# A change to a kernel

A Trainium2 kernel in raw Bass. Each change is traced through the code before it is run; then its result is given, and at the end why.

## The inputs

From the reference program:

~~~python
D_MODEL = 1024
BATCH = 1
SEQ = 256
DEPTH = 1
DEC_BATCH = 8
DEC_SEQ = 4
PAST_LEN = 1024
PAGE_SIZE = 128
ATT_HEAD_DIM = 64
ATT_WIDTH = D_MODEL // 2
ATT_HEADS = ATT_WIDTH // ATT_HEAD_DIM
DILATIONS = ((128, 1), (512, 4), (2048, 16))
MAX_WINDOW = 2048
ATT_BLOCK = 128
ROPE_DIM = ATT_HEAD_DIM // 4
ROPE_THETA = 500000.0
SSM_HEAD_DIM = 64
SSM_WIDTH = D_MODEL - ATT_WIDTH
SSM_HEADS = SSM_WIDTH // SSM_HEAD_DIM
SSM_GROUPS = 2
SSM_STATE = 128
CONV_WIDTH = 4
CONV_CH = SSM_WIDTH + 2 * SSM_GROUPS * SSM_STATE
SSM_CHUNK = 128
MIX_WIDTH = ATT_WIDTH + SSM_WIDTH
IN_WIDTH = 3 * ATT_WIDTH + SSM_WIDTH + SSM_HEADS + CONV_CH
N_MEM = 256
MEM_HEADS = 4
MEM_HEAD_DIM = 128
MEM_WIDTH = MEM_HEADS * MEM_HEAD_DIM
N_EXPERTS = 32
TOP_K = 4
D_FF = D_MODEL
SWIGLU_LIMIT = 7.0
SWIGLU_ALPHA = 1.702
MOE_BLOCK = 128
NORM_EPS = 1e-6
kernel_name = 'hymba_dilated_ssd_moe_decode_step'
~~~

The reference program's inputs, by name, type and shape:

~~~text
x_prompt: float32 [1, 256, 1024]
x_sample: float32 [8, 4, 1024]
cache_win_k: float32 [1, 8, 1024, 8, 64]
cache_win_v: float32 [1, 8, 1024, 8, 64]
state_conv: float32 [1, 8, 3, 1024]
state_ssm: float32 [1, 8, 8, 64, 128]
cache_mem_k: float32 [1, 8, 256, 4, 128]
cache_mem_v: float32 [1, 8, 256, 4, 128]
mem_prompt: float32 [1, 256, 1024]
norm_mix: float32 [1, 1024]
w_in: float32 [1, 1024, 3080]
q_gain: float32 [1, 64]
k_gain: float32 [1, 64]
conv_w: float32 [1, 4, 1024]
conv_b: float32 [1, 1024]
dt_bias: float32 [1, 8]
a_log: float32 [1, 8]
d_skip: float32 [1, 8]
ssm_out_gain: float32 [1, 512]
w_out: float32 [1, 1024, 1024]
norm_mem: float32 [1, 1024]
mem_in_gain: float32 [1, 1024]
w_mem_q: float32 [1, 1024, 512]
w_mem_k: float32 [1, 1024, 512]
w_mem_v: float32 [1, 1024, 512]
mem_q_gain: float32 [1, 128]
mem_k_gain: float32 [1, 128]
w_mem_o: float32 [1, 512, 1024]
norm_ffn: float32 [1, 1024]
w_router: float32 [1, 1024, 32]
b_router: float32 [1, 32]
w_gate_up: float32 [1, 32, 1024, 2048]
b_gate_up: float32 [1, 32, 2048]
w_down: float32 [1, 32, 1024, 1024]
b_down: float32 [1, 32, 1024]
~~~

## The kernel

This version passes the check below. Parts that the changes do not touch are left out, as marked.

~~~python
from contextlib import ExitStack
import concourse.bass as bass
import concourse.mybir as mybir
import numpy as np
F32 = mybir.dt.float32
I32 = mybir.dt.int32
U32 = mybir.dt.uint32
ALU = mybir.AluOpType
ACT = mybir.ActivationFunctionType
AX = mybir.AxisListType
P = 128
D = 1024
KT = D // P
SEQ = 256
NB = 8
NS = 4
NTS = NB * NS
PAST = 1024
NTOK = SEQ + NTS
ROWS = [P, P, NTS]
COL0 = [0, P, 2 * P]
AH, DH = 8, 64
SH, NST = 8, 128
MH, MD, NM = 4, 128, 256
NE, FF = 32, 1024
TOPK = 4
EPS = 1e-6
SLOTS = 64
# ... lines 29 to 74 left out
    step = row % NS
# ... lines 76 to 79 left out
        nk = np.arange(NTS)
# ... lines 81 to 106 left out
def build(nc, a, o, until=99):
# ... lines 108 to 111 left out
    with ExitStack() as ctx:
# ... lines 113 to 115 left out
        def sem(name):
            if name not in sems:
                sems[name] = ctx.enter_context(nc.semaphore(name))
            return sems[name]
        ring = sb("ring", [P, RING, UNIT])
        X = sb("X", [P, 3, D])
# ... lines 122 to 129 left out
        npass_i = sb("npass_i", [P, 1], I32)
        AR = 18800
        arena = sb("arena", [P, AR])
        PS = ctx.enter_context(nc.psum_tensor("PS", [P, 8, 512], F32))
        def cst(n):
            r, c, w = const_at[n]
            return CN[0:r, c:c + w]
        def rowp(n, rows=P):
            c, w = row_at[n]
            return RP[0:rows, c:c + w]
# ... lines 140 to 142 left out
        def ar(at, *dims):
            n = int(np.prod(dims))
            assert at + n <= AR, (at, dims)
            v = arena[:, at:at + n]
            if len(dims) == 1:
                return v
            names = "abcde"[:len(dims)]
            return v.rearrange("p (" + " ".join(names) + ") -> p " + " ".join(names),
                               **{names[i]: dims[i] for i in range(len(dims))})
# ... lines 152 to 167 left out
        ident = cst("ident")
        XN = ar(0, 3, D)
        hT = ar(3072, KT, NTOK)
# ... lines 171 to 180 left out
        UT = ar(16496, 8, NTOK)
        SC = ar(17000, D)
        QB = ar(0, 4, NB, NTS)
# ... lines 184 to 186 left out
        SCO = [ar(5376, 8, P), ar(3200, 8, SEQ)]
        PT = ar(13528, 2, 8, P)
        XB = ar(11008, 3, 768)
        XD = ar(1152, 3, 512)
        XDE = ar(2688, 3, 512)
        HT0 = ar(4224, 512)
        CM = ar(4736, 2, NB, NTS)
        SEG = ar(5376, SH, P)
# ... lines 195 to 200 left out
        BNM = ar(16496, 2, NB, P)
# ... lines 202 to 204 left out
        HMT = ar(5376, KT, NM)
# ... lines 206 to 208 left out
        MQ = ar(10496, 3, MH, MD)
        QMT = ar(12032, MH, NTOK)
        QMB = ar(13184, MH, NB, 32)
        SMM = ar(14208, MH, NM)
# ... lines 213 to 215 left out
        MP = ar(16256, 2, D)
# ... lines 217 to 219 left out
        BD = ar(7424, D)
# ... lines 221 to 225 left out
        SELW = ar(10464, 3, 2, SLOTS)
# ... lines 227 to 230 left out
        EROW = ar(12896, SLOTS)
        POSM = ar(12960, NE + 1, 3)
        GW = ar(13060, NE + 1, 3)
# ... lines 234 to 240 stand in the diff
        DTR = sm(56, 3, SH)
        DTA = sm(80, 3, SH)
        DTV = sm(104, 3, SH)
        ACU = sm(128, 3, SH)
# ... lines 245 to 251 left out
        NMX = sm(296, 3, 8)
        DEN = sm(320, 3, 8)
# ... lines 254 to 257 left out
        CNT = sm(428, 4)
# ... lines 259 to 263 left out
        def _(pe):
            mm = nc.tensor.matmul
            def transpose_rows(src, tiles, n0, free=None):
                for t in tiles:
                    pe.wait_ge(sem("rows_normed"), n0 + t + 1)
                    n = ROWS[t]
                    for k in range(KT):
                        bank, col = (2 * t + k // 4, k % 4 * P) if t < 2 else (4, k * n)
# ... lines 272 to 274 left out
            def loaded(name):
                u = U[name]
                pe.wait_ge(sem(f"slot{u % RING}_loaded"), 16 * slot_loads(u + 1, u % RING))
# ... lines 278 to 390 left out
            for p in range(4):
                last = mm(PS[:, 0, 64 + 8 * p:72 + 8 * p],
                          DREP[0:NTS, 2 * p:2 * p + 2, :].rearrange("p h d -> p (h d)"), cst("bsel"),
                          start=True, stop=True)
            last.then_inc(sem("cumulated"), 1)
# ... lines 396 to 407 stand in the diff
                if t:
# ... lines 409 to 418 left out
                for half in range(2):
# ... lines 420 to 431 stand in the diff
                        last = mm(PS[:, 7, g * 256:(g + 1) * 256], UT[:, 6 + g, P:2 * P],
                                  HT0[:, g * 256:(g + 1) * 256], start=True, stop=True)
                    last.then_inc(sem("y_carried_ready"), 1)
                if t == 2:
                    pe.wait_ge(sem("h0t_kept"), NB)
                    pe.wait_ge(sem("cm_ready"), 1)
                    for g in range(2):
                        for b in range(NB):
# ... lines 440 to 454 stand in the diff
            pe.wait_ge(sem("bnm_ready"), 1)
# ... lines 456 to 493 left out
                        pe.wait_ge(sem("y_kept"), 3)
# ... lines 495 to 534 left out
            def project_rows(lhs, nk, w_of, sem_out):
                for t in range(2):
                    for half in range(2):
                        w = w_of(half)
                        for k in range(nk):
                            last = mm(PS[:, 2 * t + half, :], lhs[:, k, t * P:(t + 1) * P], w(k),
# ... lines 541 to 554 stand in the diff
            for t in range(2):
                pe.wait_ge(sem("rows_normed"), 3 + t + 1)
# ... lines 557 to 581 left out
            for t in range(2):
# ... lines 583 to 598 stand in the diff
                for h in range(MH):
                    last = nc.tensor.transpose(PS[:, 3 + t, h * n:(h + 1) * n], MQ[0:n, t, h, :], ident[0:n, 0:n])
# ... lines 601 to 623 left out
            for g in range(2):
# ... lines 625 to 659 left out
                for h in range(MH):
                    last = mm(PS[:, 4, h * NTS + 16 * g:h * NTS + 16 * g + 16], MOM[:, h * P:(h + 1) * P],
# ... lines 662 to 673 stand in the diff
            for t in range(3):
                for k in range(KT):
                    last = mm(PS[0:ROWS[t], 5, t * NE:(t + 1) * NE], hT[:, k, COL0[t]:COL0[t] + ROWS[t]], WR[:, k, :],
# ... lines 677 to 679 left out
            for t in range(3):
                n = ROWS[t]
                for s in range(t + 1):
                    m = ROWS[s]
                    lhs = (cst("strict") if s == t else cst("ones"))[0:m, 0:n]
                    mm(PS[0:n, 6, t * NE:(t + 1) * NE], lhs, MSK[0:m, s, :], start=s == 0, stop=s == t)
            for s in range(3):
# ... lines 687 to 706 stand in the diff
                for k in range(KT):
                    for t in range(3):
                        m = ROWS[t]
                        last = mm(PS[:, 2, k * SLOTS:(k + 1) * SLOTS], XN[0:m, t, k * P:(k + 1) * P],
                                  SEL[0:m, t, :], start=t == 0, stop=t == 2)
                last.then_inc(sem("gathered"), 1)
            def scatter(n, t):
                pe.wait_ge(sem("scatter_added"), n + 1)
                for half in range(2):
                    r = slice(64 * half, 64 * half + 64)
                    last = mm(PS[:, 6 + half, :], SW[r, t * P:(t + 1) * P], YB[r, :],
                              start=True, stop=True)
                last.then_inc(sem("scattered"), 1)
            npass = pe.value_load(npass_i[0:1, 0:1], min_val=1, max_val=NPASS_MAX)
            with pe.Fori(0, npass) as r:
                pe.wait_ge(sem("sw_cleared"), r + 1)
                gather(r * (NE + 1))
                with pe.Fori(0, NE) as e:
                    it = r * NE + e
# ... lines 726 to 728 left out
                    pe.wait_ge(sem("act_ready"), it + 1)
# ... lines 730 to 734 left out
                    for k in range(KT):
                        j = k // 2
                        if k % 2 == 0:
                            pe.wait_ge(sem(f"slot{j}_loaded"), 16 * slot_loads(front, j) + 16 + it * 16)
# ... lines 739 to 746 left out
                    pe.wait_ge(sem("y_rows_ready"), it + 1)
# ... lines 748 to 753 stand in the diff
                    last.then_inc(sem("act_turned"), 1)
                    scatter(3 * q + 1, 1)
                    pe.wait_ge(sem("at_ready"), it + 1)
                    for k in range(KT):
                        j = 4 + k // 4
                        if k % 4 == 0:
                            pe.wait_ge(sem(f"slot{j}_loaded"), 16 * slot_loads(front, j) + 16 + it * 16)
                        if k == 4:
                            scatter(3 * q + 2, 2)
                        w = slot(j, 4, D)
# ... lines 764 to 770 stand in the diff
                    pe.wait_ge(sem("selw_ready"), it + 1)
                    for t in range(3):
                        n = ROWS[t]
                        last = nc.tensor.transpose(PS[:, 3, COL0[t]:COL0[t] + n],
                                                   SELW[0:n, t].rearrange("p a s -> p (a s)"), ident[0:n, 0:n])
                    last.then_inc(sem("sw_turned"), 1)
# ... lines 777 to 781 left out
        def _(dve):
            v = nc.vector
            own, roots = [0], [0]
            def step(ins):
                own[0] += 1
                ins.then_inc(sem("dve_steps"), 1)
            def settle():
                dve.wait_ge(sem("dve_steps"), own[0])
            def bc(ap, axis, n):
                ap = ap.unsqueeze(axis)
                shape = list(ap.shape)
                shape[axis] = n
                return ap.to_broadcast(shape)
            def inverse_root(dst):
                roots[0] += 1
# ... lines 797 to 812 stand in the diff
                    dve.wait_ge(sem("rows_turned"), n0 + t + 1)
                    for b in range(2):
                        src = (PS[:, 2 * t + b, :] if t < 2 else PS[:, 4, 4 * b * n:4 * (b + 1) * n])
                        src = src.rearrange("p (k n) -> p k n", k=4)
                        dst = hT[:, 4 * b:4 * b + 4, COL0[t]:COL0[t] + n]
                        if gain is None:
                            ins = v.tensor_copy(dst, src)
                        else:
                            ins = v.tensor_tensor(dst, src, bc(colp(gain)[:, 4 * b:4 * b + 4], 2, n), ALU.mult)
                        if b:
                            ins.then_inc(sem("cols_ready"), 1)
# ... lines 824 to 832 left out
            def rope(x, n, heads, cos, sin, scratch):
# ... lines 834 to 843 left out
                return v.tensor_tensor(x2, t[2], t[3], ALU.add)
            step(v.memset(SSQ, 1.0))
            dve.wait_ge(sem("dve_steps"), 1)
# ... lines 847 to 853 stand in the diff
                dve.wait_ge(sem("proj_kept"), 3 + t)
                x = QK[:, t].rearrange("p j h d -> p (j h) d")
                head_norm(x, P, 2 * AH, DH, None, QSC)
# ... lines 857 to 954 left out
            for t in range(3):
# ... lines 956 to 961 left out
                dve.wait_ge(sem("y_within_ready"), t)
                seg = SEG[0:n, :, 0:n].rearrange("p (a h) q -> p a h q", a=2)
                src = PS[0:n, 4:6, 0:4 * n].rearrange("p a (h q) -> p a h q", h=4)
# ... lines 965 to 971 left out
                v.tensor_tensor(seg, seg, bc(STM[0:n, :, 0:n], 2, 4), ALU.mult).then_inc(sem("decay_ready"), 1)
# ... lines 973 to 986 left out
                dve.wait_ge(sem("y_within_ready"), t + 1)
                v.tensor_tensor(y, y, PS[0:n, 6, :], ALU.add).then_inc(sem("y_kept"), 1)
                dve.wait_ge(sem("y_kept"), t + 1)
                dve.wait_ge(sem("z_silu_ready"), t + 1)
                v.tensor_tensor(y, y, Z[0:n, t, :], ALU.mult).then_inc(sem("y_gated"), 1)
                if t < 2:
                    dve.wait_ge(sem("chunk_state_ready"), t + 1)
                    if t == 1:
# ... lines 995 to 1003 stand in the diff
            for n in range(8):
# ... lines 1005 to 1007 left out
                v.tensor_tensor(dst, dst, PS[:, 4 + n % 2, :].rearrange("p (b n) -> p b n", b=4),
                                ALU.add).then_inc(sem("h_updated"), 1)
# ... lines 1010 to 1021 left out
            for g in range(2):
# ... lines 1023 to 1027 left out
                v.tensor_tensor(SS[:, 640:672], PS[:, 7, P:P + NTS], cst(f"bias_new{g}"),
                                ALU.add).then_inc(sem("scores_s_kept"), 1)
# ... lines 1030 to 1038 left out
                step(v.tensor_scalar(HD, cst("head8"), RDEN[:, 2, g:g + 1], None, ALU.mult))
                settle()
                dve.wait_ge(sem("att_rows_ready"), g + 1)
# ... lines 1042 to 1066 stand in the diff
                    ins = v.tensor_tensor(HMT[:, 4 * b:4 * b + 4, t * P:(t + 1) * P],
                                          PS[:, 5 + b, :].rearrange("p (k n) -> p k n", k=4),
                                          bc(colp("mem_in_gain")[:, 4 * b:4 * b + 4], 2, P), ALU.mult)
                ins.then_inc(sem("hm_kept"), 1)
            dve.wait_ge(sem("mkv_kept"), 2)
# ... lines 1072 to 1078 stand in the diff
                dve.wait_ge(sem("mq_kept"), t + 1)
                head_norm(MQ[0:n, t], n, MH, MD, None, SMM[:, :, 0:MD])
                v.tensor_tensor(MQ[0:n, t], MQ[0:n, t], bc(rowp("mem_q_gain", n), 1, MH),
# ... lines 1082 to 1087 left out
            for i in range(2):
# ... lines 1089 to 1091 left out
                b0 = (6, 0)[i]
# ... lines 1093 to 1097 left out
            for g in range(2):
# ... lines 1099 to 1107 left out
                if g:
                    dve.wait_ge(sem("mo_ready"), 3)
# ... lines 1110 to 1117 stand in the diff
            step(v.memset(GW, 0.0))
            dve.wait_ge(sem("logits_ready"), 1)
# ... lines 1120 to 1143 left out
            v.tensor_reduce(MSK, OH4.rearrange("p t j e -> p t e j"), AX.X, ALU.add).then_inc(sem("routed"), 1)
# ... lines 1145 to 1147 left out
            v.tensor_reduce(GW[:, 0:NE, :].rearrange("p e t -> p t e"), OH4.rearrange("p t j e -> p t e j"), AX.X,
                            ALU.add).then_inc(sem("gw_ready"), 1)
            dve.wait_ge(sem("ranks_ready"), 1)
            pos = POSM[:, 0:NE, :].rearrange("p e t -> p t e")
# ... lines 1152 to 1158 stand in the diff
            settle()
            step(v.tensor_reduce(NPF, TS[:, 0:NPASS_MAX - 1], AX.X, ALU.add))
            settle()
            v.tensor_scalar(npass_i[:, 0:1], NPF, 1.0, None, ALU.add).then_inc(sem("npass_ready"), 1)
# ... lines 1163 to 1182 stand in the diff
                v.tensor_scalar(EROW[0:NE, :], cst("ones")[0:NE, 0:SLOTS], erow_of[0:NE, bass.ds(e, 1)], None,
                                ALU.mult).then_inc(sem("erow_ready"), 1)
            erow_of = CN[:, const_at["ident"][1]:const_at["ident"][1] + P]
            dve.wait_ge(sem("npass_ready"), 1)
            npass = dve.value_load(npass_i[0:1, 0:1], min_val=1, max_val=NPASS_MAX)
# ... lines 1188 to 1206 stand in the diff
                    v.tensor_scalar(U1, gu[:, :, :, 1], 7.0, -7.0, ALU.min, ALU.max).then_inc(sem("up_ready"), 1)
                    dve.wait_ge(sem("sigmoid_ready"), it + 1)
                    v.tensor_tensor(SG, SG, G1, ALU.mult).then_inc(sem("gated"), 1)
                    dve.wait_ge(sem("gated"), it + 1)
# ... lines 1211 to 1220 stand in the diff
                for t in range(3):
                    n = ROWS[t]
# ... lines 1223 to 1229 stand in the diff
            v.memset(OH4[:, 0, 0, 0:1], 0.0).then_inc(sem("x_final"), 1)
        @block.scalar
        def _(act):
            s = nc.scalar
            heads_rooted = [0]
            def root(dst, sums, width):
                s.activation(dst, sums, ACT.Sqrt, scale=1.0 / width, bias=cst("eps")[0:dst.shape[0], :]
                             ).then_inc(sem("roots_ready"), 1)
            def root_heads(rows, heads, width):
# ... lines 1239 to 1251 stand in the diff
                             accum_out=SSQ[0:n, t:t + 1]).then_inc(sem("y_squared"), 1)
# ... lines 1253 to 1259 stand in the diff
            act.wait_ge(sem("params_loaded"), 32)
            act.wait_ge(sem("small_cleared"), 1)
            s.activation(AEX, rowp("a_log"), ACT.Exp)
            for i in range(8):
# ... lines 1264 to 1267 left out
                s.copy(dst, PS[:, i, :]).then_inc(sem("proj_kept"), 1)
# ... lines 1269 to 1274 left out
            for m in range(8):
                bank = (2 + m) % 8
# ... lines 1277 to 1310 left out
            for i in range(2):
                nk = (i + 1) * P
                act.wait_ge(sem("max_ready"), i + 1)
                for h in range(8):
                    ins = s.activation(SCO[i][:, h, :], SCO[i][:, h, :], ACT.Exp, bias=NMX[:, i, h:h + 1],
# ... lines 1316 to 1325 left out
            for i in range(2):
                act.wait_ge(sem("probs_turned"), i + 1)
                banks = (2, 3, 5, 6)
                for j in range(i + 1):
                    for c in range(2):
                        ins = s.copy(PT[:, j, 4 * c:4 * c + 4, :],
                                     PS[:, banks[2 * j + c], :].rearrange("p (h q) -> p h q", h=4))
                ins.then_inc(sem("probs_kept"), 1)
# ... lines 1334 to 1340 left out
            s.activation(DECS, PS[:, 0, 64:96].rearrange("p (c b) -> p c b", c=4),
# ... lines 1342 to 1352 stand in the diff
                    act.wait_ge(sem("y_gated"), t)
# ... lines 1354 to 1359 left out
            s.copy(HOUT, PS[:, 2, :].rearrange("p (c n) -> p c n", c=4)).then_inc(sem("state_rows_kept"), 1)
            act.wait_ge(sem("h_added"), 8)
            for g in range(2):
# ... lines 1363 to 1368 left out
                s.activation(SS, SS, ACT.Exp, bias=NMX[:, 2, g:g + 1], scale=DH ** -0.5,
                             accum_out=DEN[:, 2, g:g + 1]).then_inc(sem("exp_ready"), 1)
                act.wait_ge(sem("probs_turned"), 3 + g)
                s.copy(PTS[:, 0:4, :], PS[:, 3, :].rearrange("p (j r) -> p j r", j=4))
                s.copy(PTS[:, 4, :], PS[:, 4, 0:P]).then_inc(sem("probs_s_kept"), 1)
                s.copy(PTS[0:NTS, 5, :], PS[0:NTS, 4, P:2 * P]).then_inc(sem("probs_s_kept"), 1)
            act.wait_ge(sem("att_s_ready"), 2)
# ... lines 1376 to 1390 stand in the diff
                       PS[:, 6 + t, :].rearrange("p (h n) -> p h n", h=MH)).then_inc(sem("mk_turned_kept"), 1)
# ... lines 1392 to 1398 stand in the diff
                act.wait_ge(sem("mq_turned"), t + 1)
                s.copy(QMT[:, :, t * P:(t + 1) * P],
# ... lines 1401 to 1407 left out
            for i in range(2):
# ... lines 1409 to 1411 left out
                for h in range(MH):
                    ins = s.activation(SMM[:, h, :], PS[:, (6, 0)[i] + h // 2, h % 2 * 256:(h % 2 + 1) * 256], ACT.Exp,
# ... lines 1414 to 1422 left out
            for g in range(2):
# ... lines 1424 to 1429 left out
                s.activation(SS2, PS[:, 6, 0:NM], ACT.Exp, bias=NMX[:, 0, 4 + g:5 + g], scale=MD ** -0.5,
                             accum_out=DEN[:, 0, 4 + g:5 + g]).then_inc(sem("exp_ready"), 1)
                act.wait_ge(sem("probs_turned"), 7 + g)
                s.copy(PTM[:, 0, 0:2, :], PS[:, 7, 0:256].rearrange("p (j r) -> p j r", j=2)
# ... lines 1434 to 1448 stand in the diff
            with act.Fori(0, npass) as r:
                keep_gathered(r * (NE + 1))
                with act.Fori(0, NE) as e:
                    it = r * NE + e
                    q = r * (NE + 1) + e
                    act.wait_ge(sem("gate_ready"), it + 1)
                    s.activation(SG, G1, ACT.Sigmoid, scale=1.702).then_inc(sem("sigmoid_ready"), 1)
                    keep_gathered(q + 1)
                    act.wait_ge(sem("act_turned"), it + 1)
# ... lines 1458 to 1464 stand in the diff
            g_ = nc.gpsimd
            def bc(ap, axis, n):
                ap = ap.unsqueeze(axis)
                shape = list(ap.shape)
                shape[axis] = n
                return ap.to_broadcast(shape)
# ... lines 1471 to 1511 left out
                    pool.wait_ge(sem("h0_turned"), NB)
# ... lines 1513 to 1548 left out
        def _(sp):
# ... lines 1550 to 1594 left out
            for u, name in enumerate(UNITS):
# ... lines 1596 to 1599 left out
                if name.startswith("mem"):
                    i = int(name[3:])
                    M = slot(name, 2, 4, MH * MD)
                    for j, kv in enumerate("kv"):
                        src = a["cache_mem_" + kv][0, 2 * i:2 * i + 2].rearrange("b (t p) h d -> p (b t) (h d)", p=P)
# ... lines 1605 to 1615 left out
            def load_expert(j, e):
                src = gu[e, j] if j < 4 else dn[e, j - 4]
                dst = slot(j, 2, 2 * FF) if j < 4 else slot(j, 4, D)
                if not isinstance(e, int):
                    src = (gu[bass.ds(e, 1), j] if j < 4 else dn[bass.ds(e, 1), j - 4]).rearrange("a p t n -> (a p) t n")
                sp.dma_start(dst, src).then_inc(sem(f"slot{j}_loaded"), 16)
            base = len(UNITS) - RING
            for j in range(RING):
# ... lines 1624 to 1626 left out
                sp.wait_ge(sem(freed[name][0]), freed[name][1])
                load_expert(j, 0)
            def next_expert(used, e):
                for j in range(RING):
                    if j == 3:
                        sp.wait_ge(sem("gate_up_ready"), used + 1)
                    elif j == 5:
                        sp.wait_ge(sem("down_ready"), used + 1)
                    else:
                        sp.wait_ge(sem("expert_units_used"), 4 * used + (j + 1 if j < 3 else 4))
                    load_expert(j, e)
            with sp.Fori(1, NE) as e:
                next_expert(e - 1, e)
            npass = sp.value_load(npass_i[0:1, 0:1], min_val=1, max_val=NPASS_MAX)
            with sp.If(npass > 1):
                with sp.Fori(1, npass) as r:
                    with sp.Fori(0, NE) as e:
                        next_expert(r * NE + e - 1, e)
            sp.wait_ge(sem("x_final"), 1)
            sp.dma_start(o["y_prompt"][0].rearrange("(t p) d -> p t d", p=P), X[:, 0:2, :]).then_inc(sem("rows_stored"), 16)
            sp.dma_start(o["y_sample"].rearrange("b t d -> (b t) d"), X[0:NTS, 2, :]).then_inc(sem("rows_stored"), 16)
            sp.wait_ge(sem("rows_stored"), 32)
            sp.wait_ge(sem("prompt_state_stored"), 16)
            sp.wait_ge(sem("window_stored"), 64)
            sp.wait_ge(sem("conv_stored"), 32)
            sp.wait_ge(sem("states_stored"), 16)
            sp.wait_ge(sem("mem_stored"), 32)
# ... lines 1654 to 1687 left out
~~~

## The check

Each version is built for the chip and then run in the instruction-level simulator with its race detector on. The run must end, and the outputs must be finite and agree with the reference within bounds. A version can fail by a data race, a semaphore race, a deadlock, NaN or inf, wrong values, a read of memory that it has not written, or a refusal by the build. The simulator fills memory that was never written with NaN and refuses most reads of bytes that still belong to an earlier tile.

## Change 1, to the kernel above

~~~diff
--- before.py
+++ after.py
@@ -234,7 +234,6 @@
         MSK = ar(13160, 3, NE)
         LG = ar(13256, 3, NE)
         OH4 = ar(13352, 3, TOPK, NE)
-        GWT = ar(13736, NTOK)
         SSQ = sm(0, 3)
         RS = sm(3, 3)
         SSH = sm(8, 48)
@@ -396,12 +395,13 @@
             loaded("h0")
             pe.wait_ge(sem("probs_kept"), 2)
             H0 = slot("h0", NB, 4, NST)
-            for b in range(NB):
-                if b >= 2:
-                    pe.wait_ge(sem("h0t_kept"), b - 1)
-                for p in range(4):
-                    last = nc.tensor.transpose(PS[:, 1 + b % 2, p * P:(p + 1) * P], H0[:, b, p, :], ident)
-                last.then_inc(sem("h0_turned"), 1)
+            def turn_states(b0, b1):
+                for b in range(b0, b1):
+                    if b >= 2:
+                        pe.wait_ge(sem("h0t_kept"), b - 1)
+                    for p in range(4):
+                        last = nc.tensor.transpose(PS[:, 1 + b % 2, p * P:(p + 1) * P], H0[:, b, p, :], ident)
+                    last.then_inc(sem("h0_turned"), 1)
             H0T = slot("scratch", NB, 512)
             for t in range(3):
                 n = ROWS[t]
@@ -420,12 +420,10 @@
                     last = mm(PS[0:n, 4 + half, 0:4 * n], cst("ones")[0:n, 0:n],
                               DTRI[0:n, 4 * half:4 * half + 4, 0:n], start=True, stop=True)
                 last.then_inc(sem("arow_ready"), 1)
-                pe.wait_ge(sem("decay_ready"), t + 1)
-                pe.wait_ge(sem("y_kept"), t)
-                for h in range(SH):
-                    last = mm(PS[0:n, 6, h * DH:(h + 1) * DH], SEG[0:n, h, 0:n], XD[0:n, t, h * DH:(h + 1) * DH],
-                              start=True, stop=True)
-                last.then_inc(sem("y_within_ready"), 1)
+                if t < 2:
+                    turn_states(4 * t, 4 * t + 4)
+                if t:
+                    pe.wait_ge(sem("y_kept"), t)
                 if t == 1:
                     pe.wait_ge(sem("state_ready"), 1)
                     for g in range(2):
@@ -440,15 +438,20 @@
                             last = mm(PS[0:NTS, 7, g * 256:(g + 1) * 256], CM[:, g, b, :],
                                       H0T[:, b, g * 256:(g + 1) * 256], start=b == 0, stop=b == NB - 1)
                     last.then_inc(sem("y_carried_ready"), 1)
+                pe.wait_ge(sem("decay_ready"), t + 1)
+                for h in range(SH):
+                    last = mm(PS[0:n, 6, h * DH:(h + 1) * DH], SEG[0:n, h, 0:n], XD[0:n, t, h * DH:(h + 1) * DH],
+                              start=True, stop=True)
+                last.then_inc(sem("y_within_ready"), 1)
                 if t < 2:
                     pe.wait_ge(sem("xde_ready"), 1)
-                    pe.wait_ge(sem("h0t_kept"), NB)
                     pe.wait_ge(sem("state_ready"), t)
                     for g in range(2):
-                        last = mm(PS[:, 1, g * 256:(g + 1) * 256], XB[:, t, 512 + g * P:512 + (g + 1) * P],
+                        last = mm(PS[:, 0, g * 256:(g + 1) * 256], XB[:, t, 512 + g * P:512 + (g + 1) * P],
                                   XDE[:, t, g * 256:(g + 1) * 256], start=True, stop=True)
                     last.then_inc(sem("chunk_state_ready"), 1)
             pe.wait_ge(sem("state_ready"), 2)
+            pe.wait_ge(sem("h0t_kept"), NB)
             for p in range(4):
                 last = nc.tensor.transpose(PS[:, 2, p * P:(p + 1) * P], HT0[:, p * P:(p + 1) * P], ident)
             last.then_inc(sem("state_rows_ready"), 1)
@@ -541,14 +544,16 @@
                                       start=k == 0, stop=k == nk - 1)
                         last.then_inc(sem(sem_out), 1)
                 for k in range(nk):
-                    for half in range(2):
-                        last = mm(PS[32 * half:32 * half + 32, 4, :], lhs[:, k, SEQ:NTOK], w_of(half)(k),
-                                  start=k == 0, stop=k == nk - 1, tile_position=(0, 32 * half))
+                    for c in range(4):
+                        last = mm(PS[32 * c:32 * c + 32, 4, 0:256], lhs[:, k, SEQ:NTOK],
+                                  w_of(c // 2)(k)[:, c % 2 * 256:(c % 2 + 1) * 256],
+                                  start=k == 0, stop=k == nk - 1, tile_position=(0, 32 * c))
                 last.then_inc(sem(sem_out), 1)
             def wout(half):
-                loaded(f"wout{half}")
                 w = slot(f"wout{half}", KT, 512)
                 return lambda k: w[:, k, :]
+            loaded("wout0")
+            loaded("wout1")
             pe.wait_ge(sem("mix_ready"), 1)
             pe.wait_ge(sem("y_turned_kept"), 3)
             project_rows(mixT, 8, wout, "mixed_ready")
@@ -583,16 +588,21 @@
                 for h in range(MH):
                     last = nc.tensor.transpose(PS[:, 6 + t, h * P:(h + 1) * P], MK[:, t, h, :], ident)
                 last.then_inc(sem("mk_turned"), 1)
-            pe.wait_ge(sem("residual_ready"), 1)
+            pe.wait_ge(sem("residual_ready"), 3)
             transpose_rows(XN, (0, 1, 2), 5)
             pe.wait_ge(sem("cols_ready"), 6)
             loaded("wmq")
             w = slot("wmq", KT, 512)
-            for t in range(3):
+            for t in range(2):
                 for k in range(KT):
-                    last = mm(PS[0:ROWS[t], t, :], hT[:, k, COL0[t]:COL0[t] + ROWS[t]], w[:, k, :],
+                    last = mm(PS[:, t, :], hT[:, k, COL0[t]:COL0[t] + ROWS[t]], w[:, k, :],
                               start=k == 0, stop=k == KT - 1)
                 last.then_inc(sem("mq_ready"), 1)
+            for k in range(KT):
+                for h in range(MH):
+                    last = mm(PS[32 * h:32 * h + 32, 2, 0:MD], hT[:, k, SEQ:NTOK], w[:, k, h * MD:(h + 1) * MD],
+                              start=k == 0, stop=k == KT - 1, tile_position=(0, 32 * h))
+            last.then_inc(sem("mq_ready"), 1)
             for t in range(3):
                 n = ROWS[t]
                 pe.wait_ge(sem("mq_normed"), t + 1)
@@ -662,12 +672,12 @@
                               cst("token16"), start=True, stop=True)
                 last.then_inc(sem("mo_ready"), 1)
             def wmo(half):
-                loaded("wmo")
                 w = slot("wmo", MH, D)
                 return lambda k: w[:, k, half * 512:(half + 1) * 512]
             pe.wait_ge(sem("mo_kept"), 3)
+            loaded("wmo")
             project_rows(OT, MH, wmo, "mixed_ready")
-            pe.wait_ge(sem("residual_ready"), 2)
+            pe.wait_ge(sem("residual_ready"), 6)
             transpose_rows(XN, (0, 1, 2), 8)
             pe.wait_ge(sem("cols_ready"), 9)
             pe.wait_ge(sem("router_loaded"), 16)
@@ -687,20 +697,7 @@
                 m = ROWS[s]
                 last = mm(PS[:, 6, 96:128], cst("ones")[0:m, :], MSK[0:m, s, :], start=s == 0, stop=s == 2)
             last.then_inc(sem("ranks_ready"), 1)
-            pe.wait_ge(sem("gw_ready"), 1)
-            for t in range(3):
-                n = ROWS[t]
-                last = nc.tensor.transpose(PS[0:NE, 7, COL0[t]:COL0[t] + n], GW[0:n, 0:NE, t], ident[0:n, 0:n])
-            last.then_inc(sem("sw_turned"), 1)
-            pe.wait_ge(sem("gwt_kept"), 1)
             pe.wait_ge(sem("expert_biases_loaded"), 32)
-            for t in range(3):
-                for half in range(2):
-                    bank = 2 * t + half
-                    last = mm(PS[0:ROWS[t], bank, :], GWT[0:NE, COL0[t]:COL0[t] + ROWS[t]],
-                              BD[0:NE, half * 512:(half + 1) * 512], start=True, stop=True)
-            last.then_inc(sem("gathered"), 1)
-            pe.wait_ge(sem("scatter_added"), 1)
             front = len(UNITS)
             def gather(n):
                 pe.wait_ge(sem("sel_ready"), n + 1)
@@ -748,6 +745,9 @@
                     pe.wait_ge(sem("sw_ready"), it + 1)
                     scatter(3 * q, 0)
                     gather(q + 1)
+                    for half in range(2):
+                        mm(PS[64 * half:64 * half + 64, 5, :], EROW[0:NE, :], BD[0:NE, half * 512:(half + 1) * 512],
+                           start=True, stop=False, tile_position=(0, 64 * half))
                     pe.wait_ge(sem("act_ready"), it + 2)
                     for c in range(4):
                         last = nc.tensor.transpose(PS[:, 4, c * P:(c + 1) * P], AC[:, c * P:(c + 1) * P], ident)
@@ -764,7 +764,7 @@
                         for half in range(2):
                             last = mm(PS[64 * half:64 * half + 64, 5, :], AT[:, k % 4, 64 * (k // 4):64 * (k // 4) + 64],
                                       w[:, k % 4, half * 512:(half + 1) * 512],
-                                      start=k == 0, stop=k == KT - 1, tile_position=(0, 64 * half))
+                                      start=False, stop=k == KT - 1, tile_position=(0, 64 * half))
                         if k == 3:
                             last.then_inc(sem("expert_units_used"), 1)
                     last.then_inc(sem("down_ready"), 1)
@@ -797,16 +797,15 @@
                 dve.wait_ge(sem("roots_ready"), roots[0])
                 step(v.reciprocal(dst, dst))
                 settle()
-            def norm_rows(src, tiles, gain=None):
-                inverse_root(RS[:, 0:len(tiles)])
-                for t in tiles:
-                    n = ROWS[t]
-                    if gain is None:
-                        ins = v.tensor_scalar(XN[0:n, t, :], src[0:n, t, :], RS[0:n, t:t + 1], None, ALU.mult)
-                    else:
-                        ins = v.scalar_tensor_tensor(XN[0:n, t, :], src[0:n, t, :], RS[0:n, t:t + 1], gain[0:n],
-                                                     ALU.mult, ALU.mult)
-                    ins.then_inc(sem("rows_normed"), 1)
+            def norm_rows(src, t, gain=None):
+                n = ROWS[t]
+                inverse_root(RS[0:n, t:t + 1])
+                if gain is None:
+                    ins = v.tensor_scalar(XN[0:n, t, :], src[0:n, t, :], RS[0:n, t:t + 1], None, ALU.mult)
+                else:
+                    ins = v.scalar_tensor_tensor(XN[0:n, t, :], src[0:n, t, :], RS[0:n, t:t + 1], gain[0:n],
+                                                 ALU.mult, ALU.mult)
+                ins.then_inc(sem("rows_normed"), 1)
             def keep_columns(n0, gain=None):
                 for t in range(3):
                     n = ROWS[t]
@@ -847,7 +846,8 @@
             v.memset(small[:, 8:512], 0.0).then_inc(sem("small_cleared"), 1)
             dve.wait_ge(sem("consts_loaded"), 16)
             dve.wait_ge(sem("params_loaded"), 32)
-            norm_rows(X, (0, 1, 2))
+            for t in range(3):
+                norm_rows(X, t)
             keep_columns(0, "norm_mix")
             dve.wait_ge(sem("small_cleared"), 1)
             for t in range(2):
@@ -995,9 +995,9 @@
                         h3 = HT0.rearrange("p (h d) -> p h d", h=SH)
                         step(v.tensor_tensor(h3, h3, bc(DEC1, 2, DH), ALU.mult))
                         settle()
-                        v.tensor_tensor(HT0, HT0, PS[:, 1, :], ALU.add).then_inc(sem("state_ready"), 1)
+                        v.tensor_tensor(HT0, HT0, PS[:, 0, :], ALU.add).then_inc(sem("state_ready"), 1)
                     else:
-                        v.tensor_copy(HT0, PS[:, 1, :]).then_inc(sem("state_ready"), 1)
+                        v.tensor_copy(HT0, PS[:, 0, :]).then_inc(sem("state_ready"), 1)
                         dve.wait_ge(sem("state_ready"), 1)
             dve.wait_ge(sem("h0_scaled"), 4)
             H0 = slot("h0", NB, 4, NST)
@@ -1042,25 +1042,29 @@
                 v.tensor_tensor(SS[:, 0:512].rearrange("p (h d) -> p h d", h=AH),
                                 PS[:, 1, :].rearrange("p (h d) -> p h d", h=AH), bc(HD, 2, DH),
                                 ALU.mult).then_inc(sem("att_rows_kept"), 1)
-            def add_rows(n0, count):
-                for t in range(2):
+            def add_rows(n0, t):
+                if t < 2:
                     for half in range(2):
                         dve.wait_ge(sem("mixed_ready"), n0 + 2 * t + half + 1)
                         x = X[:, t, half * 512:(half + 1) * 512]
-                        step(v.tensor_tensor(x, x, PS[:, 2 * t + half, :], ALU.add))
-                dve.wait_ge(sem("mixed_ready"), n0 + 5)
-                for half in range(2):
-                    x = X[0:NTS, 2, half * 512:(half + 1) * 512]
-                    ins = v.tensor_tensor(x, PS[32 * half:32 * half + 32, 4, :], x, ALU.add)
-                    if not half:
-                        step(ins)
+                        ins = v.tensor_tensor(x, x, PS[:, 2 * t + half, :], ALU.add)
+                        if not half:
+                            step(ins)
+                else:
+                    dve.wait_ge(sem("mixed_ready"), n0 + 5)
+                    for c in range(4):
+                        x = X[0:NTS, 2, c * 256:(c + 1) * 256]
+                        ins = v.tensor_tensor(x, PS[32 * c:32 * c + 32, 4, 0:256], x, ALU.add)
+                        if c < 3:
+                            step(ins)
                 ins.then_inc(sem("residual_ready"), 1)
-                dve.wait_ge(sem("residual_ready"), count)
-                settle()
-            add_rows(0, 1)
+                settle()
+            for t in range(3):
+                add_rows(0, t)
             dve.wait_ge(sem("att_s_ready"), 2)
             dve.wait_ge(sem("mem_loaded"), 16)
-            norm_rows(MP, (0, 1))
+            for t in range(2):
+                norm_rows(MP, t)
             for t in range(2):
                 dve.wait_ge(sem("hm_turned"), t + 1)
                 for b in range(2):
@@ -1072,7 +1076,8 @@
             x = MK.rearrange("p t h d -> p (t h) d")
             head_norm(x, P, 8, MD, None, SMM.rearrange("p h (a d) -> p (h a) d", a=2))
             v.tensor_tensor(x, x, bc(rowp("mem_k_gain"), 1, 8), ALU.mult).then_inc(sem("mk_normed"), 1)
-            norm_rows(X, (0, 1, 2))
+            for t in range(3):
+                norm_rows(X, t)
             keep_columns(3, "norm_mem")
             for t in range(3):
                 n = ROWS[t]
@@ -1110,8 +1115,11 @@
                 v.tensor_tensor(MOM.rearrange("p (h d) -> p h d", h=MH),
                                 PS[:, 2, :].rearrange("p (h d) -> p h d", h=MH), bc(HD[:, 0:MH], 2, MD),
                                 ALU.mult).then_inc(sem("att_rows_kept"), 1)
-            add_rows(5, 2)
-            norm_rows(X, (0, 1, 2), rowp("norm_ffn"))
+            for t in range(3):
+                add_rows(5, t)
+                if t:
+                    norm_rows(X, t - 1, rowp("norm_ffn"))
+            norm_rows(X, 2, rowp("norm_ffn"))
             keep_columns(6)
             step(v.memset(LG, 0.0))
             step(v.memset(POSM, -1.0))
@@ -1152,7 +1160,8 @@
             step(v.scalar_tensor_tensor(pos[:, 0:2], MSK[:, 0:2], -1024.0,
                                         PS[:, 6, 0:64].rearrange("p (t e) -> p t e", t=2), ALU.mult, ALU.add))
             step(v.scalar_tensor_tensor(pos[0:NTS, 2], MSK[0:NTS, 2], -1024.0, PS[0:NTS, 6, 64:96], ALU.mult, ALU.add))
-            step(v.tensor_reduce(CNT[:, 0:1], PS[:, 6, 96:128], AX.X, ALU.max))
+            v.tensor_reduce(CNT[:, 0:1], PS[:, 6, 96:128], AX.X, ALU.max).then_inc(sem("scatter_added"), 1)
+            dve.wait_ge(sem("scatter_added"), 1)
             settle()
             step(v.tensor_scalar(POSM[:, 0:NE, :], POSM[:, 0:NE, :], 1024.0, None, ALU.add))
             step(v.tensor_scalar(TS[:, 0:NPASS_MAX - 1], cst("thr"), CNT[:, 0:1], None, ALU.is_lt))
@@ -1163,20 +1172,11 @@
             v.memset(YB, 0.0).then_inc(sem("y_rows_ready"), 1)
             v.memset(SW, 0.0).then_inc(sem("sw_ready"), 1)
             v.memset(AC, 0.0).then_inc(sem("act_ready"), 1)
-            dve.wait_ge(sem("gathered"), 1)
-            for t in range(3):
-                for half in range(2):
-                    n = ROWS[t]
-                    x = X[0:n, t, half * 512:(half + 1) * 512]
-                    ins = v.tensor_tensor(x, x, PS[0:n, 2 * t + half, :], ALU.add)
-                    if 2 * t + half < 5:
-                        step(ins)
-            ins.then_inc(sem("scatter_added"), 1)
-            settle()
-            dve.wait_ge(sem("scatter_added"), 1)
+            settle()
             dve.wait_ge(sem("gw_ready"), 1)
             def select(n, e):
-                dve.wait_ge(sem("gathered"), n + 1)
+                if n is not None:
+                    dve.wait_ge(sem("gathered"), n)
                 v.tensor_tensor(SEL, bc(cst("iota64"), 1, 3), bc(POSM[:, bass.ds(e, 1), :].rearrange("p a t -> p (a t)"), 2, SLOTS),
                                 ALU.is_equal).then_inc(sem("sel_ready"), 1)
             def expert_row(e):
@@ -1188,19 +1188,12 @@
             with dve.Fori(0, npass) as r:
                 dve.wait_ge(sem("sw_ready"), r * NE + 1)
                 v.memset(SW, 0.0).then_inc(sem("sw_cleared"), 1)
-                select(r * (NE + 1), 0)
+                select(None, 0)
                 expert_row(0)
                 with dve.Fori(0, NE) as e:
                     it = r * NE + e
                     q = r * (NE + 1) + e
                     select(q + 1, e + 1)
-                    dve.wait_ge(sem("sw_turned"), it + 1)
-                    posb = bc(bc(POSM[:, bass.ds(e, 1), :].rearrange("p a t -> p (a t)"), 2, 2), 3, SLOTS)
-                    gwb = bc(bc(GW[:, bass.ds(e, 1), :].rearrange("p a t -> p (a t)"), 2, 2), 3, SLOTS)
-                    v.tensor_tensor(SELW, bc(bc(cst("iota64"), 1, 2), 1, 3), posb,
-                                    ALU.is_equal).then_inc(sem("selw_compared"), 1)
-                    dve.wait_ge(sem("selw_compared"), it + 1)
-                    v.tensor_tensor(SELW, SELW, gwb, ALU.mult).then_inc(sem("selw_ready"), 1)
                     dve.wait_ge(sem("gate_up_ready"), it + 1)
                     gu = PS[:, 0:2, :].rearrange("p b (c two) -> p b c two", two=2)
                     v.tensor_scalar(G1, gu[:, :, :, 0], 7.0, None, ALU.min).then_inc(sem("gate_ready"), 1)
@@ -1211,10 +1204,17 @@
                     dve.wait_ge(sem("up_ready"), it + 1)
                     v.scalar_tensor_tensor(AC, U1.rearrange("p b c -> p (b c)"), 1.0, SG.rearrange("p b c -> p (b c)"),
                                            ALU.add, ALU.mult).then_inc(sem("act_ready"), 1)
-                    expert_row(e + 1)
+                    posb = bc(bc(POSM[:, bass.ds(e, 1), :].rearrange("p a t -> p (a t)"), 2, 2), 3, SLOTS)
+                    gwb = bc(bc(GW[:, bass.ds(e, 1), :].rearrange("p a t -> p (a t)"), 2, 2), 3, SLOTS)
+                    v.tensor_tensor(SELW, bc(bc(cst("iota64"), 1, 2), 1, 3), posb,
+                                    ALU.is_equal).then_inc(sem("selw_compared"), 1)
+                    dve.wait_ge(sem("selw_compared"), it + 1)
+                    v.tensor_tensor(SELW, SELW, gwb, ALU.mult).then_inc(sem("selw_ready"), 1)
                     for t in range(3):
                         n = ROWS[t]
                         dve.wait_ge(sem("scattered"), 3 * q + t + 1)
+                        if t == 1:
+                            expert_row(e + 1)
                         x = X[0:n, t, :].rearrange("p (b c) -> p b c", b=2)
                         v.tensor_tensor(x, x, PS[0:n, 6:8, :], ALU.add).then_inc(sem("scatter_added"), 1)
                 last = 3 * (r * (NE + 1) + NE)
@@ -1223,7 +1223,7 @@
                     dve.wait_ge(sem("scattered"), last + t + 1)
                     x = X[0:n, t, :].rearrange("p (b c) -> p b c", b=2)
                     v.tensor_tensor(x, x, PS[0:n, 6:8, :], ALU.add).then_inc(sem("scatter_added"), 1)
-                dve.wait_ge(sem("gathered"), (r + 1) * (NE + 1) + 1)
+                dve.wait_ge(sem("gathered"), (r + 1) * (NE + 1))
                 v.tensor_scalar(POSM, POSM, float(SLOTS), None, ALU.subtract).then_inc(sem("slots_moved"), 1)
                 dve.wait_ge(sem("slots_moved"), r + 1)
                 dve.wait_ge(sem("scatter_added"), last + 4)
@@ -1239,13 +1239,14 @@
                 heads_rooted[0] += 1
                 act.wait_ge(sem("head_squares_ready"), heads_rooted[0])
                 root(SSH[0:rows, 0:heads], SSH[0:rows, 0:heads], width)
-            def square_rows(src, tiles, scratch, n0):
-                for t in tiles:
-                    n = ROWS[t]
-                    s.activation(scratch[0:n, t, :], src[0:n, t, :], ACT.Square,
-                                 accum_out=SSQ[0:n, t:t + 1]).then_inc(sem("rows_squared"), 1)
-                act.wait_ge(sem("rows_squared"), n0 + len(tiles))
-                root(RS[:, 0:len(tiles)], SSQ[:, 0:len(tiles)], D)
+            rows_squared = [0]
+            def square_rows(src, t):
+                n = ROWS[t]
+                rows_squared[0] += 1
+                s.activation(XN[0:n, t, :], src[0:n, t, :], ACT.Square,
+                             accum_out=SSQ[0:n, t:t + 1]).then_inc(sem("rows_squared"), 1)
+                act.wait_ge(sem("rows_squared"), rows_squared[0])
+                root(RS[0:n, t:t + 1], SSQ[0:n, t:t + 1], D)
             def square_y(t):
                 n = ROWS[t]
                 s.activation(Z[0:n, t, :], Y[0:n, t, :], ACT.Square,
@@ -1253,7 +1254,8 @@
             act.wait_ge(sem("dve_steps"), 1)
             act.wait_ge(sem("x_loaded"), 32)
             act.wait_ge(sem("consts_loaded"), 16)
-            square_rows(X, (0, 1, 2), XN, 0)
+            for t in range(3):
+                square_rows(X, t)
             act.wait_ge(sem("conv_state_turned"), 1)
             s.copy(XS[:, :, :, 0:3], PS[:, 5, 0:192].rearrange("p (m b i) -> p m b i", m=8,
                                                                b=NB)).then_inc(sem("conv_state_kept"), 1)
@@ -1342,11 +1344,12 @@
                          ACT.Exp).then_inc(sem("ssd_exps_ready"), 1)
             H0T = slot("scratch", NB, 512)
             act.wait_ge(sem("proj_ready"), 9)
-            for b in range(NB):
-                act.wait_ge(sem("h0_turned"), b + 1)
-                s.copy(H0T[:, b, :], PS[:, 1 + b % 2, :]).then_inc(sem("h0t_kept"), 1)
-            for t in range(3):
-                n = ROWS[t]
+            for t in range(3):
+                n = ROWS[t]
+                if t < 2:
+                    for b in range(4 * t, 4 * t + 4):
+                        act.wait_ge(sem("h0_turned"), b + 1)
+                        s.copy(H0T[:, b, :], PS[:, 1 + b % 2, :]).then_inc(sem("h0t_kept"), 1)
                 act.wait_ge(sem("seg_ready"), t + 1)
                 s.activation(SEG[0:n, :, 0:n], SEG[0:n, :, 0:n], ACT.Exp).then_inc(sem("seg_exp_ready"), 1)
                 if t:
@@ -1376,15 +1379,17 @@
             s.copy(mixT[:, 0:4, SEQ:NTOK],
                    PS[:, 0, 0:P].rearrange("p (c n) -> p c n", c=4)).then_inc(sem("mix_ready"), 1)
             act.wait_ge(sem("mem_loaded"), 16)
-            square_rows(MP, (0, 1), XN, 3)
+            for t in range(2):
+                square_rows(MP, t)
             for n in range(4):
                 act.wait_ge(sem("mkv_ready"), n + 1)
                 dst = MK[:, n % 2].rearrange("p h d -> p (h d)") if n < 2 else MV[:, n % 2, :]
                 s.copy(dst, PS[:, (5, 6, 7, 5)[n], :]).then_inc(sem("mkv_kept"), 1)
             root_heads(P, 8, MD)
-            act.wait_ge(sem("residual_ready"), 1)
             act.wait_ge(sem("hm_turned"), 2)
-            square_rows(X, (0, 1, 2), XN, 5)
+            for t in range(3):
+                act.wait_ge(sem("residual_ready"), t + 1)
+                square_rows(X, t)
             for t in range(2):
                 act.wait_ge(sem("mk_turned"), t + 1)
                 s.copy(MKT[:, :, t * P:(t + 1) * P],
@@ -1392,7 +1397,12 @@
             for t in range(3):
                 n = ROWS[t]
                 act.wait_ge(sem("mq_ready"), t + 1)
-                s.copy(MQ[0:n, t].rearrange("p h d -> p (h d)"), PS[0:n, t, :]).then_inc(sem("mq_kept"), 1)
+                if t < 2:
+                    s.copy(MQ[0:n, t].rearrange("p h d -> p (h d)"), PS[0:n, t, :]).then_inc(sem("mq_kept"), 1)
+                else:
+                    for h in range(MH):
+                        ins = s.copy(MQ[0:n, t, h, :], PS[32 * h:32 * h + 32, 2, 0:MD])
+                    ins.then_inc(sem("mq_kept"), 1)
             for t in range(3):
                 root_heads(ROWS[t], MH, MD)
             for t in range(2):
@@ -1434,15 +1444,14 @@
                        ).then_inc(sem("mprobs_kept"), 1)
             act.wait_ge(sem("mo_ready"), 4)
             s.copy(OT[:, :, SEQ:NTOK], PS[:, 4, 0:P].rearrange("p (h n) -> p h n", h=MH)).then_inc(sem("mo_kept"), 1)
-            act.wait_ge(sem("residual_ready"), 2)
             act.wait_ge(sem("rows_turned"), 6)
-            square_rows(X, (0, 1, 2), XN, 8)
+            for t in range(3):
+                act.wait_ge(sem("residual_ready"), 4 + t)
+                square_rows(X, t)
             act.wait_ge(sem("top_ready"), 1)
             s.activation(TOPW, TOPW, ACT.Exp).then_inc(sem("top_exp_ready"), 1)
-            act.wait_ge(sem("sw_turned"), 1)
-            s.copy(GWT[0:NE, :], PS[0:NE, 7, 0:NTOK]).then_inc(sem("gwt_kept"), 1)
             def keep_gathered(n):
-                act.wait_ge(sem("gathered"), n + 2)
+                act.wait_ge(sem("gathered"), n + 1)
                 s.copy(XT, PS[:, 2, :].rearrange("p (k s) -> p k s", k=KT)).then_inc(sem("xt_ready"), 1)
             act.wait_ge(sem("npass_ready"), 1)
             npass = act.value_load(npass_i[0:1, 0:1], min_val=1, max_val=NPASS_MAX)
@@ -1458,7 +1467,7 @@
                     s.copy(AT, PS[:, 4, :].rearrange("p (c n) -> p c n", c=4)).then_inc(sem("at_ready"), 1)
                     act.wait_ge(sem("down_ready"), it + 1)
                     s.copy(YB, PS[:, 5, :]).then_inc(sem("y_rows_ready"), 1)
-                    act.wait_ge(sem("sw_turned"), it + 2)
+                    act.wait_ge(sem("sw_turned"), it + 1)
                     s.copy(SW[:, 0:NTOK], PS[:, 3, 0:NTOK]).then_inc(sem("sw_ready"), 1)
         @block.gpsimd
         def _(pool):
~~~

### Trace

1. Hunks in order.
- GWT is dropped.
- H0 turning moves into `turn_states`, called at t = 0 and 1 (banks 1, 2; `h0_turned`, `h0t_kept`).
- `y_carried` (bank 7) now precedes `y_within` (bank 6), and the chunk state moves from bank 1 to bank 0.
- `project_rows` puts the sample rows in four 32-partition blocks of bank 4, and the `loaded` calls move.
- MQ's tile 2 is split by head in bank 2.
- Residual, square and norm go tile by tile (`residual_ready` 3 and 6, `rows_squared`).
- The expert-bias product becomes a `start=True` matmul into bank 5 from EROW and BD, the counts of `gathered` and `sw_turned` shift, and the first `scatter_added` moves to the CNT reduce.
- SELW and `expert_row` move later in the vector loop.

2. Can `turn_states` deadlock? At t = 0 the PE turns b = 0, 1, then waits `h0t_kept` 1 and 2. ACT at t = 0 first copies b = 0..3 on `h0_turned` 1..4, before it needs `seg_ready`. At t = 1 the PE turns b = 4 on `h0t_kept` 3, already met. b = 6 and 7 need 5 and 6, which ACT gives at the head of its t = 1. ACT reaches there after its t = 0 seg exp, fed by `arow_ready` 1, which precedes the turning. The order closes.

3. The pool waits `h0_turned` NB, now met only in the PE's t = 1. If the pool made `xde_ready` or DTRI after that wait, t = 0 would hang. Those pool lines are left out, so this stays open.

4. Bank 0 for the chunk state: who still reads the cumulated columns? ACT reads `PS[:, 0, 64:96]` for DECS before its t loop. Before bank 0 is written the PE waits `decay_ready` 1, given by a vector op that needs ACT's `seg_exp_ready` 1, behind DECS in ACT order. Vector reads of bank 0 placed before its loop are also behind `decay_ready`. At t = 1 the PE waits `state_ready` 1, which is the copy out of bank 0. The DVE lines read the same bank 0 that the PE writes.

5. `y_carried` moved ahead of `decay_ready`. At t = 1 it waits `y_kept` 1 and `state_ready` 1; at t = 2 `y_kept` 2, `h0t_kept` 8 and `cm_ready`. The `y_kept` op is the last add of a tile, so bank 7's earlier read is done. Whether the scores feeding STM sit in bank 7 is in lines left out. HT0 is rescaled only after `chunk_state_ready` 2, behind `y_carried` in PE order. After the loop, bank 2 is turned behind `h0t_kept` NB.

6. `project_rows`: out `PS[32c:32c+32, 4, 0:256]`, tile position (0, 32c), c = 0..3. The Trainium skill's PSUM page says that `first_mm` clears bits per bank and quadrant, so four open groups in four quadrants do not disturb each other. `add_rows` reads partitions 32c into X at 0..31 with one PSUM input; legal. MQ uses quadrants of bank 2 likewise, free after `cols_ready` 6. `loaded("wout1")` comes just before the projection with no PE work between, so no new cycle.

7. Is X read before its add lands? In `add_rows` the last op increments `residual_ready` and `settle` does not cover it. `norm_rows` first waits `roots_ready`, and ACT's root follows `residual_ready` t+1 (or 4+t). That orders it. The root counts match: X 3, MP 2, X 3, X 3 on both engines, with the head roots between in unchanged places. RS and SSQ use a separate column per tile, so ACT's root for tile 1 does not touch the vector's column 0. `rows_squared` runs 1..11, one wait each.

8. XN as scratch: the MP squares are as before; the second X set waits `hm_turned` 2; the third waits `rows_turned` 6. However, ACT may now write XN[0] while the PE still projects OT for tiles 1 and 2. OT's address is left out; overlap with words 0..2047 would be a race. No printed line shows it.

9. `gathered`: `gather(n)` yields n+1. `keep_gathered(0)` waits 1; `keep_gathered(q+1)` waits q+2; `select(q+1)` waits q+1, so gather q has finished with SEL. Pass end waits (r+1)*33, all gathers of r+1 passes, which covers `select(None, 0)` of the next pass.

10. `scatter_added`: the CNT reduce supplies the first increment; scatter 0 waits 1 before writing bank 6. The POSM reads of bank 6 precede the reduce on the same queue, strict FIFO. Later values 3q+t+2 fit `last + 4` at pass end.

11. SELW lost its `sw_turned` wait. At trip it it is written after `gate_up_ready` it+1; those matmuls follow the SELW transposes of trip it-1 in PE order, and matmuls complete in order. Bank 3 is protected by `sw_ready` it+1. ACT waits `sw_turned` it+1, matching one increment per trip. No first-trip surplus is needed now.

12. EROW: the new matmul sits before `scatter(3q+1, 1)`, whose `scattered` 3q+2 the vector awaits (t = 1) before `expert_row(e+1)`. So EROW still holds e. e+1 = 32 reads identity column 32, zeros in rows 0..31. The next trip's row arrives without needing later PE work, so no cycle.

13. Bank 5: `y_rows_ready` it+1 precedes the bias matmul, so the previous YB copy is done. Halves occupy quadrants 0-1 and 2-3, each with its own `start=True`; the down matmuls add with `start=False`. Each used slot gets BD[e], weighted later by SW, replacing gw·BD. Unused slots carry weight zero. Values agree, over several passes too.

14. BD (7424..8447) now lives through the loop. Between BD's end at 8448 and SELW at 10464 lie 2016 words, room for hidden buffers above BD; nothing printed overlaps BD. BD is loaded under `expert_biases_loaded` 32, still awaited.

15. Remaining removed waits: `gw_ready` is still awaited by the vector before SELW. POSM and the memsets are covered by the added `settle()`. Bank 2's last readers are the residual adds, long before gather 0.

16. Weighing: no printed line gives a fault. The riskiest new access is the bias read of EROW, closed by the wait on `scattered` 3q+2 ahead of `expert_row(e+1)`. Open are OT's address and the pool's order around `h0_turned`; a race or a hang there would be the failure. The forecast is a pass.

Verdict before the run: it passes the check (chance of passing: 77 in 100).

### Result

The version read memory that it had not written, or went out of bounds.

~~~text
RuntimeError: Attempt to read data for sbuf tensor npass_i (id: 16) accessed memory that's uninitialized
~~~

## Trying a fix

The message names `npass_i`, read before any write. Its printed writer is the vector's `tensor_scalar` into `npass_i[:, 0:1]`, which gives `npass_ready`. ACT and DVE wait `npass_ready` 1 before their `value_load`; the PE has no such wait. Before the change the PE waited `scatter_added` 1, which the vector gave only after its bias adds, hence after that write. The hunk removes this wait. The PE now gives `ranks_ready`, waits only for `expert_biases_loaded` 32, and reads, while the vector still needs POSM, CNT and NPF steps. Moving the first `scatter_added` onto the CNT reduce also means that restoring the old wait would not suffice. The PE needs `npass_ready` 1 directly before its load. SP's load comes after waits on `gate_up_ready`, given behind the PE's load, so the same wait covers it.

~~~diff
--- before.py
+++ after.py
@@ -715,4 +715,5 @@
                               start=True, stop=True)
                 last.then_inc(sem("scattered"), 1)
+            pe.wait_ge(sem("npass_ready"), 1)
             npass = pe.value_load(npass_i[0:1, 0:1], min_val=1, max_val=NPASS_MAX)
             with pe.Fori(0, npass) as r:
~~~

The vector reaches `npass_ready` on `ranks_ready`, which the PE gave earlier, and its next steps need nothing later from the PE, so the wait closes no cycle. The semaphore has one increment, so no count shifts. The loop's own waits cover SW, YB and AC. What may still show is a fault that this one hid: the shifted loop counts, BD's lifetime against left-out buffers, or XN against OT. These weigh less than the evident missing wait. Chance of passing: 84 in 100.

The patched version passed the check.

The run confirms that one PE wait clears the message; the patched version was not run on a chip. The patch cures the fault and gives up no part of the change. SP needs no second wait. That `gate_up_ready` is given behind the PE's load rests on left-out lines; printed code also closes it, as `next_expert` awaits `down_ready`, given in the PE's loop. The reordered hunks passed together, none tested alone.

## Why change 1 failed

The rule that decides the case is on the Trainium skill's overview page: the engines run in parallel and synchronize only through semaphores. In the passing kernel the PE's order came from the vector's queue, since the awaited increment was issued after the trip count's write. A chip would be harmed too: the PE could take a stale trip count and run a different number of passes from the other engines (not run).

The trace in hindsight. Step 15 went wrong. It says "Remaining removed waits" but lists only `gw_ready`, POSM, the memsets and bank 2. The removed `pe.wait_ge(sem("scatter_added"), 1)` was never followed on the PE side. Step 10 treated `scatter_added` only as a guard for bank 6 and as a count. Step 16's "no printed line gives a fault" is therefore false as well. Step 15 is also wrong on the memsets: `settle()` counts only ops issued through `step`, so the memsets of YB, SW and AC are ordered by their own semaphores, not by it. It is wrong on bank 2 too: the residual adds are not its last readers before gather 0. `transpose_rows(XN, (0, 1, 2), 8)` fills bank 2 again for tile 1, and `keep_columns(6)` reads it. That read is still ordered, since the PE waits `cols_ready` 9 before the router.

The fault could be found in the printed lines by comparing what each engine awaits before its `value_load`.

Step 12 checked only that EROW is not overwritten early. That the row is written before the read was left open; `gather(q + 1)` closes it, since its `sel_ready` q+2 follows `expert_row(e)` in the vector's queue.

Step 8's OT and step 3's pool order were open questions, not faults found; the patched version passed with those lines unchanged.

To carry over. When a block is deleted with its waits, list every later read on that engine that each wait also ordered, including a register load such as `value_load`. When a semaphore's first increment moves earlier, check again what its waiters relied on.
